# A change to a kernel

A Trainium2 kernel in Tile for eight cores. Each change is traced through the code before it is run; then its result is given, and at the end why.

## The inputs

From the reference program:

~~~python
D_MODEL = 1024
BATCH = 1
SEQ = 1024
DEPTH = 1
ATTN_HEADS = 8
HEAD_DIM = 64
ATTN_WIDTH = ATTN_HEADS * HEAD_DIM
CONV_WIDTH = D_MODEL - ATTN_WIDTH
CONV_KERNEL = 31
D_FF = 2816
FFN_KERNEL = 3
BLOCK_Q = 128
IN_WIDTH = 3 * ATTN_WIDTH + 2 * CONV_WIDTH
EPS = 1e-6
kernel_name = "hybrid_stickbreak_conformer_convffn"
_drawn_inputs = setup_float32
def setup_float32(seed: int = 0) -> dict:
    key = jax.random.key(0)
    ks = jax.random.split(key, 16)
    f32 = jnp.float32
    out_scale = (2.0 * DEPTH) ** -0.5
    def nrm(k, shape, s):
        return jax.random.normal(k, shape, f32) * s
    return {
        "x": jax.random.normal(ks[0], (BATCH, SEQ, D_MODEL), f32),
        "norm1_g": 1.0 + nrm(ks[1], (DEPTH, D_MODEL), 0.02),
        "w_in": nrm(ks[2], (DEPTH, D_MODEL, IN_WIDTH), D_MODEL ** -0.5),
        "q_norm_g": 1.0 + nrm(ks[3], (DEPTH, HEAD_DIM), 0.02),
        "k_norm_g": 1.0 + nrm(ks[4], (DEPTH, HEAD_DIM), 0.02),
        "conv_dw_w": nrm(ks[5], (DEPTH, CONV_KERNEL, CONV_WIDTH), CONV_KERNEL ** -0.5),
        "conv_dw_b": nrm(ks[6], (DEPTH, CONV_WIDTH), 0.01),
        "conv_ln_g": 1.0 + nrm(ks[7], (DEPTH, CONV_WIDTH), 0.02),
        "conv_ln_b": nrm(ks[8], (DEPTH, CONV_WIDTH), 0.01),
        "w_out": nrm(ks[9], (DEPTH, D_MODEL, D_MODEL), D_MODEL ** -0.5 * out_scale),
        "norm2_g": 1.0 + nrm(ks[10], (DEPTH, D_MODEL), 0.02),
        "w_up": nrm(ks[11], (DEPTH, D_MODEL, 2 * D_FF), D_MODEL ** -0.5),
        "ffn_dw_w": nrm(ks[12], (DEPTH, FFN_KERNEL, D_FF), FFN_KERNEL ** -0.5),
        "ffn_dw_b": nrm(ks[13], (DEPTH, D_FF), 0.01),
        "w_down": nrm(ks[14], (DEPTH, D_FF, D_MODEL), D_FF ** -0.5 * out_scale),
    }
def setup_float32(seed=0):
    import zlib
    import numpy as np
    out = dict(_drawn_inputs(seed))
    spreads = {}
    factors = {'norm1_g': 5.309,
     'q_norm_g': 8.0,
     'k_norm_g': 8.0,
     'conv_dw_b': 8.0,
     'conv_ln_g': 22.666,
     'conv_ln_b': 46.503,
     'norm2_g': 5.506,
     'ffn_dw_b': 32.201}
    for name, (base, spread) in spreads.items():
        noise = np.random.default_rng([zlib.crc32(name.encode()), seed]).standard_normal(out[name].shape)
        drawn = base * np.exp(spread * noise) if base else spread * noise
        out[name] = __import__('jax').numpy.asarray(drawn.astype(out[name].dtype))
    for name, factor in factors.items():
        out[name] = (out[name] * factor).astype(out[name].dtype)
    return out
def setup_inputs():
    return {k: jnp.asarray(v).astype(jnp.bfloat16) for k, v in setup_float32(0).items()}
~~~

## The kernel

This version passes the check below. Lines that stand in the diff are not repeated here, as marked.

~~~python
# ... lines 1 to 3 stand in the diff
from concourse.libnrt import get_dma_mask_from_physical, logical_to_physical_core_id, CoreAddress
BF = mybir.dt.bfloat16
F32 = mybir.dt.float32
I32 = mybir.dt.int32
ALU = mybir.AluOpType
ACTF = mybir.ActivationFunctionType
ET = mybir.EngineType
GROUPS = [list(range(8))]
EPS = 1e-6
S = 1024
# ... lines 14 to 19 stand in the diff
            "conv_dw_b": (None, ("core_a", "core_b", "hbm"))}
def _constants():
    eye = np.eye(128, dtype=np.float32)
    t = np.arange(128)
    neg = np.where(t[None, :] >= t[:, None], -1e30, 0.0).astype(np.float32)
    m512 = np.full((128, 128), 1.0 / 512, np.float32)
# ... lines 26 to 32 stand in the diff
    x = ins["x"]
    pid = nc.sync.partition_id()
    cdram = nc.inline_tensor(_constants(), name="ktable")
# ... lines 36 to 150 stand in the diff
            pt = mm_bank([128, 8, 128], BF)
# ... lines 152 to 158 stand in the diff
            else:
                nc.scalar.copy(dst, pt[:])
                nc.vector.scalar_tensor_tensor(junk[:], xs[i][:], 1.0, xs[i][:], ALU.mult, ALU.mult,
                                               accum_out=ss[:, i:i + 1])
        def proj_qk(h):
            c = slice(h * 4, h * 4 + 4)
            nc.vector.tensor_scalar(ms[:, c, 2], ss[:, c], 1.0 / D, EPS, ALU.mult, ALU.add)
# ... lines 166 to 172 stand in the diff
                nc.tensor.matmul(pm[:, j, :], lhsT=sq[:, j * 128:(j + 1) * 128], rhs=halfm, start=True, stop=True)
            nc.vector.scalar_tensor_tensor(ms[:, c, 0:2], ms[:, c, 2:3].to_broadcast([128, 4, 2]), EPS, pm[:],
                                           ALU.mult, ALU.add)
            rsqrt(nc.vector, rs[:, c, :], ms[:, c, :], rt[:, c, :])
            nc.vector.tensor_copy(rsb[:, c, :], rs[:, c, :])
            prr = mm_bank([128, 512])
            for w in range(2):
                for j in range(4):
# ... lines 181 to 187 stand in the diff
        def proj_v(h):
            pv = mm_bank([128, 4, 64])
            for j in range(4):
                for k in range(8):
                    nc.tensor.matmul(pv[:, j, :], lhsT=xT[h][:, k, j * 128:(j + 1) * 128], rhs=wg[:, k, 128:192],
                                     start=(k == 0), stop=(k == 7))
            for j in range(4):
                i = h * 4 + j
                nc.vector.tensor_scalar(V[i][:], pv[:, j, :], rs[:, i, 2:3], None, ALU.mult)
        def proj_ab(h):
            prb = mm_bank([128, 512])
            for j in range(4):
# ... lines 200 to 231 stand in the diff
                nc.tensor.matmul(z[:, 0:w], lhsT=qT[h][:, (i % 4) * 128:(i % 4) * 128 + 128], rhs=kT[c][:, 0:w],
                                 start=True, stop=(c != h))
# ... lines 234 to 402 stand in the diff
~~~

## The check

Each version is built for the chip and then run in the instruction-level simulator with its race detector on. The run must end, and the outputs must be finite and agree with the reference within bounds. A version can fail by a data race, a semaphore race, a deadlock, NaN or inf, wrong values, a read of memory that it has not written, or a refusal by the build. The simulator fills memory that was never written with NaN and refuses most reads of bytes that still belong to an earlier tile. Tile gives a tile its slot at its first write; tiles of one tag take their slots in the order in which the code first writes them, while other ready work may be reordered; a deadlock over slots is found when the kernel is built. The race detector takes semaphore waits and drains, with what follows from them, as order. Queue order serves between TensorE's matmuls and transposes, except in the row-tile case below; on another engine it does not order a compute instruction's write after an earlier compute instruction's read, whatever the distance. It also counts as data races, when nothing orders them, two engines on one PSUM bank and 32-partition quadrant, reads included; two matmuls from different row tiles of one tiling mode into one bank and quadrant; and two Pool instructions in which different Q7 cores both read or both write the same 16 partitions, the cores being counted from each operand's start partition. A wait on an engine's compute instruction covers its earlier compute instructions. Most reads of SBUF or PSUM bytes last written under another tensor's name are refused, padding included.

## Change 1, to the kernel above

~~~diff
--- before.py
+++ after.py
@@ -1,3 +1,4 @@
+from contextlib import ExitStack
 import numpy as np
 import ml_dtypes
 from concourse import mybir, bass
@@ -14,6 +15,7 @@
 D = 1024
 DFF = 2816
 NF = DFF // 128
+DEPTH = 3
 T = 130
 def input_shard_spec():
     return {"conv_dw_w": (None, None, ("core_a", "core_b", "hbm")),
@@ -26,7 +28,7 @@
     m1024 = np.full((128, 128), 1.0 / 1024, np.float32)
     i2 = np.concatenate([np.eye(64), np.eye(64)], 0).astype(np.float32)
     half = np.stack([t < 64, t >= 64], 1).astype(np.float32) / 64.0
-    return np.concatenate([eye, neg, m512, m1024, i2, half], 1).astype(ml_dtypes.bfloat16)
+    return np.concatenate([eye, half, neg, i2, m512, m1024], 1).astype(ml_dtypes.bfloat16)
 def kernel(tc, ins, outs):
     nc = tc.nc
     out = outs[0]
@@ -36,115 +38,134 @@
     fl = np.ones((8, 128), np.float32)
     fl[0] = 0.0
     fdram = nc.inline_tensor(fl, name="kflag")
-    from contextlib import ExitStack
+    def after(a, b):
+        tc.add_manual_dep(a.ins, b.ins.name,
+                          mybir.DependencyInfo(mybir.DependencyClass.Sync, mybir.DependencyReason.DATA),
+                          reason="order")
     with tc.sbuf_pool(name="sb", bufs=1) as sb, tc.psum_pool(name="ps", bufs=1) as ps, ExitStack() as stk:
-        early = ExitStack()
-        ep = early.enter_context(tc.sbuf_pool(name="ep", bufs=1))
-        rot = early.enter_context(tc.sbuf_pool(name="rot", bufs=2))
+        e0s, e1s, e2s = ExitStack(), ExitStack(), ExitStack()
+        e0 = e0s.enter_context(tc.sbuf_pool(name="e0", bufs=1))
+        e1 = e1s.enter_context(tc.sbuf_pool(name="e1", bufs=1))
         def mm_bank(shape, dt=F32):
             return ps.tile(shape, dt, tag="mm", bufs=3, name="mmb")
-        cst = sb.tile([128, 578], BF, name="cst")
-        nc.scalar.dma_start(out=cst[:], in_=cdram[:, :])
-        ident = cst[:, 0:128]
-        negm = cst[:, 128:256]
-        m512 = cst[:, 256:384]
-        m1024 = cst[:, 384:512]
-        i2 = cst[:, 512:576]
-        halfm = cst[:, 576:578]
         def rsqrt(eng, y, v, tmp):
             eng.tensor_scalar(y.bitcast(I32), v.bitcast(I32), -0.5, float(0x5F3759DF), ALU.mult, ALU.add)
             for _ in range(2):
                 eng.scalar_tensor_tensor(tmp, y, -0.5, y, ALU.mult, ALU.mult)
                 eng.tensor_tensor(tmp, tmp, v, ALU.mult)
                 eng.scalar_tensor_tensor(y, tmp, 1.5, y, ALU.add, ALU.mult)
-        wi = ep.tile([128, 8, 5, 64], BF, name="wi")
+        cst = sb.tile([128, 578], BF, name="cst")
+        xs = [e1.tile([128, 1024], BF, name=f"xs{i}") for i in range(8)]
+        wi = e1.tile([128, 8, 5, 64], BF, name="wi")
         w_in_v = ins["w_in"][0].rearrange("(k p) (s c) -> p k s c", p=128, s=5)
+        par = sb.tile([104, 128], BF, name="par")
+        par2 = sb.tile([34, 128], BF, name="par2")
+        def load_x(eng, i):
+            eng.dma_start(out=xs[i][:], in_=x[0, i * 128:(i + 1) * 128, :])
+        nc.scalar.dma_start(out=cst[:], in_=cdram[:, :])
+        load_x(nc.sync, 0)
+        nc.scalar.dma_start(out=par[0:8, :], in_=ins["norm1_g"][0].rearrange("(a b) -> a b", b=128))
+        load_x(nc.sync, 1)
+        nc.scalar.dma_start(out=par2[0:1, 0:64], in_=ins["q_norm_g"][:, :])
         for k in range(8):
             nc.sync.dma_start(out=wi[:, k], in_=w_in_v[:, k, :, bass.ds(pid * 64, 64)])
-        xs = []
-        for i in range(8):
-            xt = ep.tile([128, 1024], BF, name=f"xs{i}")
-            nc.sync.dma_start(out=xt[:], in_=x[0, i * 128:(i + 1) * 128, :])
-            xs.append(xt)
-        par = sb.tile([104, 128], BF, name="par")
-        nc.scalar.dma_start(out=par[0:8, :], in_=ins["norm1_g"][0].rearrange("(a b) -> a b", b=128))
-        par2 = sb.tile([50, 128], BF, name="par2")
-        nc.scalar.dma_start(out=par2[0:1, 0:64], in_=ins["q_norm_g"][:, :])
+            if k in (1, 4):
+                load_x(nc.scalar, 2 + (k > 1))
         nc.scalar.dma_start(out=par2[0:1, 64:128], in_=ins["k_norm_g"][:, :])
-        for hh in range(2):
-            cs = slice(hh * 64, hh * 64 + 64)
-            nc.gpsimd.dma_start(out=par2[1:2, cs], in_=ins["conv_dw_b"][:, :])
-            nc.gpsimd.dma_start(out=par2[2:33, cs], in_=ins["conv_dw_w"][0])
-            nc.gpsimd.dma_start(out=par2[33:41, cs], in_=ins["conv_ln_g"][0].rearrange("(a b) -> a b", b=64))
-            nc.gpsimd.dma_start(out=par2[41:49, cs], in_=ins["conv_ln_b"][0].rearrange("(a b) -> a b", b=64))
-        nc.gpsimd.dma_start(out=par2[49:50, :], in_=ins["norm2_g"][0:1, 0:128])
-        nc.scalar.dma_start(out=par[8:16, :], in_=ins["norm2_g"][0].rearrange("(a b) -> a b", b=128))
+        for i in range(4, 8):
+            load_x(nc.sync, i)
+        nc.gpsimd.dma_start(out=par2[1:2, :].rearrange("a (h c) -> a h c", h=2),
+                            in_=ins["conv_dw_b"][:, :].unsqueeze(1).to_broadcast([1, 2, 64]))
+        nc.gpsimd.dma_start(out=par2[2:33, :].rearrange("a (h c) -> a h c", h=2),
+                            in_=ins["conv_dw_w"][0].unsqueeze(1).to_broadcast([31, 2, 64]))
+        nc.gpsimd.dma_start(out=par2[33:34, :], in_=ins["norm2_g"][0:1, 0:128])
+        nc.gpsimd.dma_start(out=par[8:16, :], in_=ins["norm2_g"][0].rearrange("(a b) -> a b", b=128))
         nc.gpsimd.dma_start(out=par[16:82, :], in_=ins["ffn_dw_w"][0].rearrange("k (a b) -> (k a) b", b=128))
         nc.gpsimd.dma_start(out=par[82:104, :], in_=ins["ffn_dw_b"][0].rearrange("(a b) -> a b", b=128))
+        lnp = sb.tile([128, 2, 4], BF, name="lnp")
+        nc.gpsimd.dma_start(out=lnp[:, 0], in_=ins["conv_ln_g"][0].rearrange("(p a) -> p a", a=4))
+        nc.gpsimd.dma_start(out=lnp[:, 1], in_=ins["conv_ln_b"][0].rearrange("(p a) -> p a", a=4))
+        ident = cst[:, 0:128]
+        halfm = cst[:, 128:130]
+        negm = cst[:, 130:258]
+        i2 = cst[:, 258:322]
+        m512 = cst[:, 322:450]
+        m1024 = cst[:, 450:578]
         flag = sb.tile([128, 1], F32, name="flag")
         nc.sync.dma_start(out=flag[:], in_=fdram[bass.ds(pid, 1), :].rearrange("a p -> p a"))
         xo = sb.tile([128, 1024], BF, name="xo")
         nc.sync.dma_start(out=xo[:], in_=x[0, bass.ds(pid * 128, 128), :])
         xh = sb.tile([2, 1024], BF, name="xh")
         nc.sync.dma_start(out=xh[:], in_=x[0, bass.ds(((pid + 7) % 8) * 128 + 126, 2), :])
-        wo = sb.tile([128, 8, 1024], BF, name="wo")
-        for hh in range(2):
-            nc.sync.dma_start(out=wo[hh * 64:hh * 64 + 64],
-                              in_=ins["w_out"][0, hh * 512:hh * 512 + 512, :].rearrange("(r p) n -> p r n", p=64))
+        bulk = []
+        def bulk_load(o, i):
+            b = nc.sync.dma_start(out=o, in_=i)
+            if len(bulk) >= DEPTH:
+                after(b, bulk[-DEPTH])
+            bulk.append(b)
+        wo = sb.tile([128, 2, 4, 1024], BF, name="wo")
+        for hh in (1, 0):
+            w_out_v = ins["w_out"][0, hh * 512:hh * 512 + 512, :].rearrange("(p a) n -> p a n", a=4)
+            for b in range(2):
+                bulk_load(wo[:, hh, 2 * b:2 * b + 2], w_out_v[:, 2 * b:2 * b + 2])
         wu = []
-        wd = []
         w_up_v = ins["w_up"][0].rearrange("(k p) n -> p k n", p=128)
         w_dn_v = ins["w_down"][0].rearrange("(f p) n -> p f n", p=128)
         def load_up(pool, g):
-            wg_ = (sb if g == 9 else pool).tile([128, 8, 256], BF, name=f"wug{g}")
+            wg_ = pool.tile([128, 8, 256], BF, name=f"wug{g}")
             wv_ = pool.tile([128, 8, 256], BF, name=f"wuv{g}")
-            nc.sync.dma_start(out=wg_[:], in_=w_up_v[:, :, g * 256:g * 256 + 256])
-            nc.sync.dma_start(out=wv_[:], in_=w_up_v[:, :, DFF + g * 256:DFF + g * 256 + 256])
+            bulk_load(wg_[:], w_up_v[:, :, g * 256:g * 256 + 256])
+            bulk_load(wv_[:], w_up_v[:, :, DFF + g * 256:DFF + g * 256 + 256])
             wu.append((wg_, wv_))
-        for g in range(9):
+        for g in range(10):
             load_up(sb, g)
-        pp = mm_bank([128, 104], BF)
-        nc.tensor.transpose(pp[:], par[:], ident[0:104, 0:104])
+        wg = e0.tile([128, 8, 320], BF, name="wg")
         pcol = sb.tile([128, 104], F32, name="pcol")
-        nc.vector.tensor_copy(pcol[:], pp[:])
-        g1 = pcol[:, 0:8]
+        pcol2 = sb.tile([128, 34], F32, name="pcol2")
+        gqk = sb.tile([128, 1], F32, name="gqk")
+        g1c = sb.tile([128, 8], F32, name="g1c")
+        wtab = sb.tile([128, 16, 2], F32, name="wtab")
+        cmat = e0.tile([128, 32, 64], BF, name="cmat")
+        nc.gpsimd.memset(wtab[:], 0.0)
         g2 = pcol[:, 8:16]
         fw = pcol[:, 16:82].rearrange("p (k f) -> p k f", k=3)
         fb = pcol[:, 82:104]
-        pp2 = mm_bank([128, 50], BF)
-        nc.tensor.transpose(pp2[:], par2[:], ident[0:50, 0:50])
-        pcol2 = sb.tile([128, 50], F32, name="pcol2")
-        nc.vector.tensor_copy(pcol2[:], pp2[:])
-        gqk = sb.tile([128, 1], F32, name="gqk")
-        nc.vector.tensor_scalar(gqk[0:64], pcol2[0:64, 0:1], 0.125, None, ALU.mult)
-        nc.vector.tensor_copy(gqk[64:128], pcol2[64:128, 0:1])
         cb = pcol2[:, 1:2]
-        lng = pcol2[:, 33:41]
-        lnb = pcol2[:, 41:49]
-        wg = ep.tile([128, 8, 320], BF, name="wg")
-        for k in range(8):
-            nc.vector.tensor_scalar(wg[:, k, :], wi[:, k].rearrange("p s c -> p (s c)"), g1[:, k:k + 1], None, ALU.mult)
-        wtab = sb.tile([128, 16, 2], F32, name="wtab")
-        nc.vector.memset(wtab[:], 0.0)
-        cw = pcol2[:, 2:33]
-        nc.vector.tensor_copy(wtab[0:64, :, 0], cw[0:64, 0:31:2])
-        nc.vector.tensor_copy(wtab[0:64, 1:16, 1], cw[0:64, 1:31:2])
-        nc.vector.tensor_copy(wtab[64:128, 0:15, 0], cw[64:128, 1:31:2])
-        nc.vector.tensor_copy(wtab[64:128, :, 1], cw[64:128, 0:31:2])
-        cmat = ep.tile([128, 32, 64], BF, name="cmat")
-        nc.gpsimd.tensor_tensor(
-            cmat[:], i2.unsqueeze(1).to_broadcast([128, 32, 64]),
-            wtab[:].rearrange("p a b -> p (a b)").unsqueeze(2).to_broadcast([128, 32, 64]), ALU.mult)
+        def fold_g1():
+            pg = mm_bank([128, 8], BF)
+            nc.tensor.transpose(pg[:], par[0:8, :], ident[0:8, 0:8])
+            nc.vector.tensor_copy(g1c[:], pg[:])
+            for k in range(8):
+                eng = nc.vector if k % 2 == 0 else nc.gpsimd
+                eng.tensor_scalar(wg[:, k, :], wi[:, k].rearrange("p s c -> p (s c)"), g1c[:, k:k + 1], None, ALU.mult)
+        def conv_params():
+            pp2 = mm_bank([128, 34], BF)
+            nc.tensor.transpose(pp2[:], par2[:], ident[0:34, 0:34])
+            nc.vector.tensor_copy(pcol2[:], pp2[:])
+            nc.vector.tensor_scalar(gqk[0:64], pcol2[0:64, 0:1], 0.125, None, ALU.mult)
+            nc.vector.tensor_copy(gqk[64:128], pcol2[64:128, 0:1])
+            cw = pcol2[:, 2:33]
+            nc.gpsimd.tensor_copy(wtab[0:64, :, 0], cw[0:64, 0:31:2])
+            nc.gpsimd.tensor_copy(wtab[0:64, 1:16, 1], cw[0:64, 1:31:2])
+            nc.gpsimd.tensor_copy(wtab[64:128, 0:15, 0], cw[64:128, 1:31:2])
+            nc.gpsimd.tensor_copy(wtab[64:128, :, 1], cw[64:128, 0:31:2])
+            nc.gpsimd.tensor_tensor(
+                cmat[:], i2.unsqueeze(1).to_broadcast([128, 32, 64]),
+                wtab[:].rearrange("p a b -> p (a b)").unsqueeze(2).to_broadcast([128, 32, 64]), ALU.mult)
+        def late_params():
+            pp = mm_bank([128, 104], BF)
+            nc.tensor.transpose(pp[:], par[:], ident[0:104, 0:104])
+            nc.vector.tensor_copy(pcol[:], pp[:])
         ss = sb.tile([128, 8], F32, name="ss")
         ms = sb.tile([128, 8, 3], F32, name="ms")
         rs = sb.tile([128, 8, 3], F32, name="rs")
         rt = sb.tile([128, 8, 3], F32, name="rt")
         rsb = sb.tile([128, 8, 3], BF, name="rsb")
-        xT = [ep.tile([128, 8, 512], BF, name=f"xT{h}") for h in range(2)]
-        qT = [ep.tile([64, 512], BF, name=f"qT{h}") for h in range(2)]
-        kT = [ep.tile([64, 512], BF, name=f"kT{h}") for h in range(2)]
-        V = [ep.tile([128, 64], BF, name=f"V{i}") for i in range(8)]
-        cph = ep.tile([128, 15 + 512], BF, name="cph")
+        xT = [e0.tile([128, 8, 512], BF, name=f"xT{h}") for h in range(2)]
+        qT = [e0.tile([64, 512], BF, name=f"qT{h}") for h in range(2)]
+        kT = [e0.tile([64, 512], BF, name=f"kT{h}") for h in range(2)]
+        V = [e0.tile([128, 64], BF, name=f"V{i}") for i in range(8)]
+        cph = e0.tile([128, 15 + 512], BF, name="cph")
         nc.gpsimd.memset(cph[:, 0:15], 0.0)
         def load_tile(i):
             h = i // 4
@@ -152,7 +173,7 @@
             for k in range(8):
                 nc.tensor.transpose(pt[:, k, :], xs[i][:, k * 128:(k + 1) * 128], ident)
             dst = xT[h][:, :, (i % 4) * 128:(i % 4) * 128 + 128]
-            junk = rot.tile([128, 1024], BF, name="junk")
+            junk = e1.tile([128, 1024], BF, tag="junk", bufs=2, name="junk")
             if i % 2 == 0:
                 nc.vector.tensor_copy(dst, pt[:])
                 nc.scalar.activation(junk[:], xs[i][:], ACTF.Square, accum_out=ss[:, i:i + 1])
@@ -166,7 +187,7 @@
             pq = mm_bank([128, 512])
             for k in range(8):
                 nc.tensor.matmul(pq[:], lhsT=wg[:, k, 0:128], rhs=xT[h][:, k, :], start=(k == 0), stop=(k == 7))
-            sq = rot.tile([128, 512], BF, name="sq")
+            sq = e0.tile([128, 512], BF, tag="sq", bufs=1, name="sq")
             nc.scalar.activation(sq[:], pq[:], ACTF.Square)
             pm = mm_bank([128, 4, 2])
             for j in range(4):
@@ -181,7 +202,7 @@
                     nc.tensor.matmul(prr[w * 64:w * 64 + 64, j * 128:(j + 1) * 128],
                                      lhsT=rsb[:, h * 4 + j, w:w + 1].to_broadcast([128, 64]),
                                      rhs=ident, start=True, stop=True)
-            rr = rot.tile([128, 512], F32, name="rr")
+            rr = e0.tile([128, 512], F32, tag="rr", bufs=2, name="rr")
             nc.scalar.activation(rr[:], prr[:], ACTF.Copy, scale=gqk[:, 0:1])
             nc.vector.tensor_tensor(qT[h][:], pq[0:64], rr[0:64], ALU.mult)
             nc.vector.tensor_tensor(kT[h][:], pq[64:128], rr[64:128], ALU.mult)
@@ -200,32 +221,47 @@
                 i = h * 4 + j
                 nc.tensor.matmul(prb[:, j * 128:(j + 1) * 128], lhsT=rsb[:, i, 2:3].to_broadcast([128, 128]),
                                  rhs=ident, start=True, stop=True)
-            rb = rot.tile([128, 512], F32, name="rb")
+            rb = e0.tile([128, 512], F32, tag="rr", bufs=2, name="rb")
             nc.scalar.copy(rb[:], prb[:])
             pab = mm_bank([128, 512])
             for k in range(8):
                 nc.tensor.matmul(pab[:], lhsT=wg[:, k, 192:320], rhs=xT[h][:, k, :], start=(k == 0), stop=(k == 7))
-            ab = rot.tile([128, 512], BF, name="ab")
+            ab = e0.tile([128, 512], BF, tag="ab", bufs=2, name="ab")
             nc.vector.tensor_tensor(ab[:], pab[:], rb[:], ALU.mult)
-            sg = rot.tile([64, 512], BF, name="sg")
+            sg = e0.tile([64, 512], BF, tag="sg", bufs=2, name="sg")
             nc.scalar.activation(sg[:], ab[64:128, :], ACTF.Sigmoid)
             for p in range(2):
-                nc.vector.tensor_tensor(cph[p * 64:p * 64 + 64, 15 + h * 256:15 + h * 256 + 256],
+                nc.gpsimd.tensor_tensor(cph[p * 64:p * 64 + 64, 15 + h * 256:15 + h * 256 + 256],
                                         ab[0:64, p::2], sg[:, p::2], ALU.mult)
         snd_a = sb.tile([64, 8, T], BF, name="snd_a")
-        snd_c = sb.tile([128, 8, T], BF, name="snd_c")
+        snd_c = sb.tile([64, 8, T], BF, name="snd_c")
         nc.gpsimd.memset(snd_a[:, 0, 0:2], 0.0)
-        nc.gpsimd.memset(snd_c[64:128, 0, 0:2], 0.0)
-        Pt = []
-        for i in range(8):
-            p_ = ep.tile([128, 128 * (i + 1) + 2], BF, name=f"Pt{i}")
-            nc.gpsimd.memset(p_[:, 128 * (i + 1) + 1:128 * (i + 1) + 2], 1.0)
-            Pt.append(p_)
+        nc.gpsimd.memset(snd_c[:, 0, 0:2], 0.0)
+        rca = sb.tile([128, 4, T], BF, name="rca")
+        rcc = sb.tile([128, 4, T], BF, name="rcc")
+        for i in range(2):
+            load_tile(i)
+        fold_g1()
+        for i in range(2, 4):
+            load_tile(i)
+        conv_params()
+        proj_qk(0)
+        proj_v(0)
+        for i in range(4, 8):
+            load_tile(i)
+        e1s.close()
+        e2 = e2s.enter_context(tc.sbuf_pool(name="e2", bufs=1))
+        NP = 3
+        Pt = [e2.tile([128, 1028], F32, name=f"Pt{i}") for i in range(NP)]
+        for p_ in Pt:
+            nc.gpsimd.memset(p_[:, 0:1], 1.0)
+        count = [0]
         def attend(i):
             W = 128 * (i + 1)
             h = i // 4
-            beta = rot.tile([128, 1024], BF, name="beta")
-            keep = rot.tile([128, 1024], F32, name="keep")
+            P = Pt[count[0] % NP]
+            count[0] += 1
+            keep = e2.tile([128, 1024], F32, tag="keep", bufs=2, name="keep")
             for c in range(h + 1):
                 w = min(512, W - c * 512)
                 z = ps.tile([128, 512], F32, tag="z", bufs=3, name="z")
@@ -234,169 +270,175 @@
                 if c == h:
                     nc.tensor.matmul(z[:, w - 128:w], lhsT=ident, rhs=negm, start=False, stop=True)
                 nc.scalar.activation(keep[:, c * 512:c * 512 + w], z[:, 0:w], ACTF.Sigmoid, scale=-1.0)
-                nc.scalar.activation(beta[:, c * 512:c * 512 + w], z[:, 0:w], ACTF.Sigmoid)
-            P = Pt[i]
-            nc.vector.tensor_tensor_scan(P[:, 1:W + 1][:, ::-1], keep[:, 0:W][:, ::-1], keep[:, 0:W][:, ::-1], 1.0,
-                                         ALU.mult, ALU.bypass)
-            wt = rot.tile([128, 1024], BF, name="wt")
-            nc.vector.tensor_tensor(wt[:, 0:W], beta[:, 0:W], P[:, 2:W + 2], ALU.mult)
+            kr = keep[:, 0:W][:, ::-1]
+            nc.vector.tensor_tensor_scan(P[:, 1:W + 1], kr, kr, 1.0, ALU.mult, ALU.bypass)
+            wt = e2.tile([128, 1024], BF, tag="wt", bufs=2, name="wt")
+            eng = nc.gpsimd
+            eng.tensor_tensor(wt[:, 0:W], P[:, 0:W][:, ::-1], P[:, 1:W + 1][:, ::-1], ALU.subtract)
             pt = ps.tile([128, 8, 128], BF, tag="wt", bufs=2, name="ptw")
             for j in range(i + 1):
                 nc.tensor.transpose(pt[:, j, :], wt[:, j * 128:(j + 1) * 128], ident)
-            WT = rot.tile([128, 8, 128], BF, name="WT")
+            WT = e2.tile([128, 8, 128], BF, tag="WT", bufs=2, name="WT")
             nc.scalar.copy(WT[:, 0:i + 1, :], pt[:, 0:i + 1, :])
             po = mm_bank([64, 128])
             for j in range(i + 1):
                 nc.tensor.matmul(po[:], lhsT=V[j][:], rhs=WT[:, j, :], start=(j == 0), stop=(j == i))
             nc.vector.tensor_copy(snd_a[:, i, 2:T], po[:])
             if i < 7:
-                nc.gpsimd.tensor_copy(snd_a[:, i + 1, 0:2], snd_a[:, i, 128:130])
-        for i in range(4):
-            load_tile(i)
-        proj_qk(0)
-        proj_v(0)
-        for i in range(4, 8):
-            load_tile(i)
+                nc.vector.tensor_copy(snd_a[:, i + 1, 0:2], po[:, 126:128])
+        attend(2)
         proj_qk(1)
         proj_v(1)
+        attend(3)
         proj_ab(0)
         proj_ab(1)
+        attend(7)
         pc = mm_bank([128, 512])
         for m in range(16):
             nc.tensor.matmul(pc[:], lhsT=cmat[:, 2 * m:2 * m + 2, :].rearrange("p a b -> p (a b)"),
                              rhs=cph[:, m:m + 512], start=(m == 0), stop=(m == 15))
         for q in range(2):
-            nc.scalar.activation(snd_c[64:128, :, 2 + q:T:2], pc[q * 64:q * 64 + 64, :].rearrange("p (a b) -> p a b", a=8),
+            nc.scalar.activation(snd_c[:, :, 2 + q:T:2], pc[q * 64:q * 64 + 64, :].rearrange("p (a b) -> p a b", a=8),
                                  ACTF.Identity, bias=cb[q * 64:q * 64 + 64])
-        nc.gpsimd.tensor_copy(snd_c[64:128, 1:8, 0:2], snd_c[64:128, 0:7, 128:130])
-        mixT = sb.tile([128, 8, T], BF, name="mixT")
-        rc = sb.tile([128, 8, T], BF, name="rc")
-        with tc.collective(replica_groups=GROUPS, shared_outs=[rc[64:128]], sems=1) as cc:
-            inc = cc.remote_dma_broadcast_einops(rc[64:128], snd_c[64:128], remote_sem=cc.sems[0],
-                                                 rearrange="R p S f -> S p R f")
-            cc.wait_inc(cc.sems[0], inc, acquire=[rc[64:128]])
-        for i in (0, 1, 2, 3, 7, 6, 5, 4):
-            attend(i)
-        with tc.collective(replica_groups=GROUPS, shared_outs=[mixT[0:64]], sems=1) as cc:
-            inc = cc.remote_dma_broadcast_einops(mixT[0:64], snd_a[:], remote_sem=cc.sems[0],
-                                                 rearrange="R p S f -> S p R f")
-            cc.wait_inc(cc.sems[0], inc, acquire=[mixT[0:64]])
-        early.close()
+        nc.gpsimd.tensor_copy(snd_c[:, 1:8, 0:2], snd_c[:, 0:7, 128:130])
+        with tc.collective(replica_groups=GROUPS, shared_outs=[rcc[:]], sems=1) as cc:
+            inc = cc.remote_dma_broadcast_einops(rcc[:], snd_c[:], remote_sem=cc.sems[0],
+                                                 rearrange="R (p a) S f -> S (R p) a f", sizes=dict(a=4))
+            cc.wait_inc(cc.sems[0], inc, acquire=[rcc[:]])
+        attend(6)
+        attend(5)
+        late_params()
+        attend(4)
+        lnf = sb.tile([128, 2, 4], F32, name="lnf")
+        nc.gpsimd.tensor_copy(lnf[:], lnp[:])
+        pmu = mm_bank([128, T])
+        for a in range(4):
+            nc.tensor.matmul(pmu[:], lhsT=m512, rhs=rcc[:, a, :], start=(a == 0), stop=(a == 3))
+        xc = sb.tile([128, 4, T], BF, name="xc")
+        nc.vector.tensor_tensor(xc[:], rcc[:], pmu[:].unsqueeze(1).to_broadcast([128, 4, T]), ALU.subtract)
+        xq = sb.tile([128, 4, T], BF, name="xq")
+        nc.gpsimd.tensor_tensor(xq[:], xc[:], xc[:], ALU.mult)
+        pva = mm_bank([128, T])
+        for a in range(4):
+            nc.tensor.matmul(pva[:], lhsT=m512, rhs=xq[:, a, :], start=(a == 0), stop=(a == 3))
+        lv = sb.tile([128, 3, T], F32, name="lv")
+        nc.vector.tensor_scalar(lv[:, 0], pva[:], EPS, None, ALU.add)
+        rsqrt(nc.vector, lv[:, 2], lv[:, 0], lv[:, 1])
+        yn = xq
+        nc.gpsimd.tensor_tensor(yn[:], xc[:], lv[:, 2].unsqueeze(1).to_broadcast([128, 4, T]), ALU.mult)
+        ysg = xc
+        mixc = sb.tile([128, 4, T], BF, name="mixc")
+        for a in range(4):
+            nc.scalar.activation(ysg[:, a], yn[:, a], ACTF.Sigmoid, scale=lnf[:, 0, a:a + 1], bias=lnf[:, 1, a:a + 1])
+            nc.gpsimd.tensor_scalar(mixc[:, a], yn[:, a], lnf[:, 0, a:a + 1], lnf[:, 1, a:a + 1], ALU.mult, ALU.add)
+        nc.gpsimd.tensor_tensor(mixc[:], mixc[:], ysg[:], ALU.mult)
+        attend(1)
+        attend(0)
+        with tc.collective(replica_groups=GROUPS, shared_outs=[rca[:]], sems=1) as cc:
+            inc = cc.remote_dma_broadcast_einops(rca[:], snd_a[:], remote_sem=cc.sems[0],
+                                                 rearrange="R (p a) S f -> S (R p) a f", sizes=dict(a=4))
+            cc.wait_inc(cc.sems[0], inc, acquire=[rca[:]])
+        base = sb.tile([128, 8, T], F32, name="base")
+        for d in range(8):
+            dc = slice(d * 128, d * 128 + 128)
+            px = mm_bank([128, T])
+            for a in range(4):
+                nc.tensor.matmul(px[:], lhsT=wo[:, 1, a, dc], rhs=mixc[:, a, :], start=(a == 0), stop=False)
+            nc.tensor.matmul(px[:, 0:2], lhsT=xh[:, dc], rhs=ident[0:2, 0:2], start=False, stop=False)
+            nc.tensor.matmul(px[:, 2:T], lhsT=xo[:, dc], rhs=ident, start=False, stop=True)
+            nc.vector.tensor_copy(base[:, d], px[:])
+        e2s.close()
+        e0s.close()
         late = stk.enter_context(tc.sbuf_pool(name="late", bufs=1))
-        rot = stk.enter_context(tc.sbuf_pool(name="rot2", bufs=2))
-        for g in range(9, 11):
-            load_up(late, g)
-        for g in range(NF // 2):
-            wd_ = late.tile([128, 2, 1024], BF, name=f"wd{g}")
-            nc.sync.dma_start(out=wd_[:], in_=w_dn_v[:, 2 * g:2 * g + 2, :])
-            wd.append(wd_)
-        hi = slice(64, 128)
-        pmu = mm_bank([128, T])
-        for r in range(8):
-            nc.tensor.matmul(pmu[:], lhsT=m512[hi, :], rhs=rc[hi, r, :], start=(r == 0), stop=(r == 7))
-        mu = late.tile([128, T], F32, name="mu")
-        nc.scalar.copy(mu[hi], pmu[hi])
-        xc = late.tile([128, 8, T], BF, name="xc")
-        nc.gpsimd.tensor_tensor(xc[hi], rc[hi], mu[hi].unsqueeze(1).to_broadcast([64, 8, T]), ALU.subtract)
-        xq = late.tile([128, 8, T], BF, name="xq")
-        nc.gpsimd.tensor_tensor(xq[hi], xc[hi], xc[hi], ALU.mult)
-        pva = mm_bank([128, T])
-        for r in range(8):
-            nc.tensor.matmul(pva[:], lhsT=m512[hi, :], rhs=xq[hi, r, :], start=(r == 0), stop=(r == 7))
-        lr = late.tile([128, T], F32, name="lr")
-        lv = late.tile([128, 2, T], F32, name="lv")
-        nc.vector.tensor_scalar(lv[hi, 0], pva[hi], EPS, None, ALU.add)
-        rsqrt(nc.vector, lr[hi], lv[hi, 0], lv[hi, 1])
-        yn = xq
-        nc.gpsimd.tensor_tensor(yn[hi], xc[hi], lr[hi].unsqueeze(1).to_broadcast([64, 8, T]), ALU.mult)
-        yv = late.tile([128, 8, T], BF, name="yv")
-        for r in range(8):
-            nc.gpsimd.tensor_scalar(yv[hi, r, :], yn[hi, r, :], lng[hi, r:r + 1], lnb[hi, r:r + 1], ALU.mult, ALU.add)
-        ysg = xc
-        nc.scalar.activation(ysg[hi], yv[hi], ACTF.Sigmoid)
-        nc.gpsimd.tensor_tensor(mixT[hi], yv[hi], ysg[hi], ALU.mult)
+        load_up(late, 10)
+        wd = [late.tile([128, NF, 512], BF, name=f"wd{c}") for c in range(2)]
+        for c in range(2):
+            for f0 in range(0, NF, 4):
+                f1 = min(NF, f0 + 4)
+                bulk_load(wd[c][:, f0:f1], w_dn_v[:, f0:f1, c * 512:c * 512 + 512])
+        x2 = late.tile([128, 8, T], F32, name="x2")
         x2b = late.tile([128, 8, T], BF, name="x2b")
-        x2g = late.tile([128, 8, T], F32, name="x2g")
-        x2q = rc
+        x2q = late.tile([128, 8, T], BF, name="x2q")
         pms = ps.tile([128, T], F32, tag="wt", bufs=2, name="pms")
         for d in range(8):
             dc = slice(d * 128, d * 128 + 128)
             px = mm_bank([128, T])
-            for r in range(8):
-                nc.tensor.matmul(px[:], lhsT=wo[:, r, dc], rhs=mixT[:, r, :], start=(r == 0), stop=False)
-            nc.tensor.matmul(px[:, 0:2], lhsT=xh[:, dc], rhs=ident[0:2, 0:2], start=False, stop=False)
-            nc.tensor.matmul(px[:, 2:T], lhsT=xo[:, dc], rhs=ident, start=False, stop=True)
-            nc.scalar.activation(x2q[:, d, :], px[:], ACTF.Square)
-            nc.vector.tensor_scalar(x2g[:, d, :], px[:], g2[:, d:d + 1], None, ALU.mult)
-            nc.vector.tensor_copy(x2b[:, d, :], px[:])
-            nc.tensor.matmul(pms[:], lhsT=m1024, rhs=x2q[:, d, :], start=(d == 0), stop=(d == 7))
-        r2 = late.tile([128, T], F32, name="r2")
-        rv = late.tile([128, 2, T], F32, name="rv")
+            for a in range(4):
+                nc.tensor.matmul(px[:], lhsT=wo[:, 0, a, dc], rhs=rca[:, a, :], start=(a == 0), stop=(a == 3))
+            nc.vector.tensor_tensor(x2[:, d], px[:], base[:, d], ALU.add)
+            nc.scalar.activation(x2q[:, d], x2[:, d], ACTF.Square)
+            nc.gpsimd.tensor_copy(x2b[:, d], x2[:, d])
+        for d in range(8):
+            nc.tensor.matmul(pms[:], lhsT=m1024, rhs=x2q[:, d], start=(d == 0), stop=(d == 7))
+        rv = late.tile([128, 3, T], F32, name="rv")
         nc.vector.tensor_scalar(rv[:, 0], pms[:], EPS, None, ALU.add)
-        rsqrt(nc.vector, r2[:], rv[:, 0], rv[:, 1])
+        rsqrt(nc.vector, rv[:, 2], rv[:, 0], rv[:, 1])
         hT = [late.tile([128, T], BF, name=f"hT{d}") for d in range(8)]
         for d in range(8):
-            nc.vector.tensor_tensor(hT[d][:], x2g[:, d, :], r2[:], ALU.mult)
+            nc.vector.scalar_tensor_tensor(hT[d][:], x2[:, d], g2[:, d:d + 1], rv[:, 2], ALU.mult, ALU.mult)
+        PIECES = ((0, 512), (512, 256), (768, 256))
         po = [ps.tile([128, 512], F32, tag="wt", bufs=2, name=f"po{c}") for c in range(2)]
-        ev = [late.tile([128, 8, 512], BF, name=f"ev{c}") for c in range(2)]
-        for c in range(2):
-            nc.gpsimd.memset(ev[c][:].rearrange("p a b -> p (a b)").bitcast(F32), 0.0)
+        po.append(mm_bank([128, 512]))
+        ev = [late.tile([128, 8, n], BF, name=f"ev{c}") for c, (_, n) in enumerate(PIECES)]
+        so = [late.tile([128, n], BF, name=f"so{c}") for c, (_, n) in enumerate(PIECES)]
+        for e in ev:
+            nc.gpsimd.memset(e[:].rearrange("p a b -> p (a b)").bitcast(F32), 0.0)
         acts = []
         def down(c, f):
-            nc.tensor.matmul(po[c][:], lhsT=acts[f][:], rhs=wd[f // 2][:, f % 2, c * 512:c * 512 + 512],
+            o, n = PIECES[c]
+            nc.tensor.matmul(po[c][:, 0:n], lhsT=acts[f][:], rhs=wd[o // 512][:, f, o % 512:o % 512 + n],
                              start=(f == 0), stop=False)
         def resid(c):
-            for d in range(4):
-                nc.tensor.matmul(po[c][:, d * 128:d * 128 + 128], lhsT=x2b[:, c * 4 + d, 2:T], rhs=ident,
-                                 start=False, stop=(d == 3))
-        def finish(c):
-            so = late.tile([128, 512], BF, name=f"so{c}")
-            nc.scalar.copy(so[:, 0:256], po[c][:, 0:256])
-            nc.vector.tensor_copy(so[:, 256:512], po[c][:, 256:512])
-            with tc.collective(replica_groups=GROUPS, shared_outs=[ev[c][:]], sems=3, alternate_barrier_sems=True) as cc:
+            o, n = PIECES[c]
+            for d in range(n // 128):
+                nc.tensor.matmul(po[c][:, d * 128:d * 128 + 128], lhsT=x2b[:, o // 128 + d, 2:T], rhs=ident,
+                                 start=False, stop=(d == n // 128 - 1))
+        with tc.collective(replica_groups=GROUPS, shared_outs=[e[:] for e in ev], sems=5,
+                           alternate_barrier_sems=True) as cc:
+            def finish(c):
+                o, n = PIECES[c]
+                nc.scalar.copy(so[c][:, 0:n // 2], po[c][:, 0:n // 2])
+                nc.vector.tensor_copy(so[c][:, n // 2:n], po[c][:, n // 2:n])
                 for arm in tc.SwitchCoreId([ET.Pool], n=512):
                     r = arm.logical % 8
                     me = arm.pa
                     node = arm.logical // 128
-                    base = (arm.logical - r) % 128
-                    tgt = logical_to_physical_core_id(base, node)
+                    first = (arm.logical - r) % 128
+                    tgt = logical_to_physical_core_id(first, node)
                     ta = CoreAddress.from_physical(tgt)
-                    cc.remote_dma(ev[c][:, r, :], so[:], remote_sem=cc.sems[1 + c], pid=ta.pnc, routing_id=ta.rid,
+                    cc.remote_dma(ev[c][:, r, :], so[c][:], remote_sem=cc.sems[2 + c], pid=ta.pnc, routing_id=ta.rid,
                                   dma_engine_mask=get_dma_mask_from_physical(me.phys, tgt))
                     if r == 0:
                         tot = 0
                         for q in range(8):
-                            src = logical_to_physical_core_id(base + q, node)
+                            src = logical_to_physical_core_id(first + q, node)
                             tot += bin(get_dma_mask_from_physical(src, me.phys)).count("1")
-                        cc.wait_inc(cc.sems[1 + c], tot, acquire=[ev[c][:]])
-            nc.sync.dma_start(out=out[0].rearrange("(r p) n -> p r n", p=128)[:, :, c * 512:c * 512 + 512], in_=ev[c][:])
-        for f in range(NF):
-            fs = slice((f % 2) * 128, (f % 2) * 128 + 128)
-            wgt, wvt = wu[f // 2]
-            gv = ps.tile([128, 512], F32, tag="z", bufs=3, name="gv")
-            for k in range(8):
-                nc.tensor.matmul(gv[:, 0:T], lhsT=wgt[:, k, fs], rhs=hT[k][:], start=(k == 0), stop=(k == 7))
-            for k in range(8):
-                nc.tensor.matmul(gv[:, 256:384], lhsT=wvt[:, k, fs], rhs=hT[k][:, 2:T], start=(k == 0), stop=(k == 7))
-            gt = rot.tile([128, T], F32, name="gt")
-            nc.scalar.copy(gt[:], gv[:, 0:T])
-            nc.vector.tensor_scalar(gt[:, 0:2], gt[:, 0:2], flag[:, 0:1], None, ALU.mult)
-            t1 = rot.tile([128, 128], F32, name="t1")
-            nc.vector.tensor_scalar(t1[:], gt[:, 0:128], fw[:, 0, f:f + 1], fb[:, f:f + 1], ALU.mult, ALU.add)
-            t2 = t1
-            nc.vector.scalar_tensor_tensor(t2[:], gt[:, 1:129], fw[:, 1, f:f + 1], t1[:], ALU.mult, ALU.add)
-            t3 = rot.tile([128, 128], F32, name="t3")
-            nc.vector.scalar_tensor_tensor(t3[:], gt[:, 2:130], fw[:, 2, f:f + 1], t2[:], ALU.mult, ALU.add)
-            sl = t3
-            nc.scalar.activation(sl[:], t3[:], ACTF.Silu)
-            a = late.tile([128, 128], BF, name=f"act{f}")
-            nc.vector.tensor_tensor(a[:], gv[:, 256:384], sl[:], ALU.mult)
-            acts.append(a)
-        for f in range(NF):
-            down(0, f)
-        resid(0)
-        finish(0)
-        for f in range(NF):
-            down(1, f)
-        resid(1)
-        finish(1)
+                        cc.wait_inc(cc.sems[2 + c], tot, acquire=[ev[c][:]])
+                nc.sync.dma_start(out=out[0].rearrange("(r p) n -> p r n", p=128)[:, :, o:o + n], in_=ev[c][:])
+            for f in range(NF):
+                fs = slice((f % 2) * 128, (f % 2) * 128 + 128)
+                wgt, wvt = wu[f // 2]
+                gv = ps.tile([128, 512], F32, tag="z", bufs=3, name="gv")
+                for k in range(8):
+                    nc.tensor.matmul(gv[:, 0:T], lhsT=wgt[:, k, fs], rhs=hT[k][:], start=(k == 0), stop=(k == 7))
+                for k in range(8):
+                    nc.tensor.matmul(gv[:, 256:384], lhsT=wvt[:, k, fs], rhs=hT[k][:, 2:T], start=(k == 0),
+                                     stop=(k == 7))
+                gt = late.tile([128, T], F32, tag="gt", bufs=2, name="gt")
+                nc.scalar.copy(gt[:], gv[:, 0:T])
+                nc.vector.tensor_scalar(gt[:, 0:2], gt[:, 0:2], flag[:, 0:1], None, ALU.mult)
+                t1 = late.tile([128, 128], F32, tag="t1", bufs=2, name="t1")
+                nc.vector.tensor_scalar(t1[:], gt[:, 0:128], fw[:, 0, f:f + 1], fb[:, f:f + 1], ALU.mult, ALU.add)
+                nc.vector.scalar_tensor_tensor(t1[:], gt[:, 1:129], fw[:, 1, f:f + 1], t1[:], ALU.mult, ALU.add)
+                t3 = late.tile([128, 128], F32, tag="t3", bufs=2, name="t3")
+                nc.vector.scalar_tensor_tensor(t3[:], gt[:, 2:130], fw[:, 2, f:f + 1], t1[:], ALU.mult, ALU.add)
+                sl = late.tile([128, 128], F32, tag="sl", bufs=2, name="sl")
+                nc.scalar.activation(sl[:], t3[:], ACTF.Silu)
+                a = late.tile([128, 128], BF, name=f"act{f}")
+                nc.vector.tensor_tensor(a[:], gv[:, 256:384], sl[:], ALU.mult)
+                acts.append(a)
+            for c in range(3):
+                for f in range(NF):
+                    down(c, f)
+                resid(c)
+                finish(c)
~~~

### Trace

1. The diff in order.
   - The constant table is re-ordered, with matching `cst` slices. `DEPTH = 3` and `after` are added.
   - Pools `ep`/`rot` become `e0`, `e1`, `e2`. Loads are re-ordered; `bulk_load` chains sync DMAs.
   - `wo` becomes `[128, 2, 4, 1024]`, and ten `load_up` groups go to `sb` (before: nine and a half).
   - Parameter folding moves into functions. `snd_c` is 64 partitions; `rca` and `rcc` are `[128, 4, T]`.
   - `attend` runs 2, 3, 7, 6, 5, 4, 1, 0 and uses a difference of products. The conv half's norm and `base` move ahead of `late`.
   - `late` holds group 10, `wd` as two tiles, `x2` and a new `sl`. The output goes out in three pieces under one collective with `sems=5`.

2. Constants. The concatenation is eye 128, half 2, neg 128, i2 64, m512 128, m1024 128. The edges are 128, 130, 258, 322, 450, 578, and the slices name exactly these.

3. Does the new weight formula hold? With `P[0]=1`, the scan over `kr` gives `P[k]` = product of the last k keeps. At column j, `P[:, 0:W][:, ::-1]` is `P[W-1-j]` and `P[:, 1:W+1][:, ::-1]` is `P[W-j]`. Their difference is `P[W-1-j]*(1-keep[j])`, which is beta times the old product. For i=0, W=128: column 127 gives `P[0]-P[1]`. For i=7, W=1024: index 1024 lies inside 1028 columns. The values agree.

4. Are the attention inputs ready? `attend(2)` follows `proj_qk(0)` and `proj_v(0)`, and needs qT[0], kT[0] and V[0..2]. `attend(7)` follows both projections. `Pt` rotates over three tiles, each with column 0 set by the memset and never overwritten, because the scan starts at column 1. The halo now comes from `po[:, 126:128]` on VectorE, which may read PSUM. Halo column 0 is zeroed by memset, and i=0..6 fill 1..7.

5. Channel layout. `"R (p a) S f -> S (R p) a f"` with a=4 places source channel 4p+a of core R at partition 16R+p, that is global channel 4(16R+p)+a. `lnp` with `"(p a) -> p a"` and `w_out_v` with the same split use this index. `pmu` sums 4 slices over 128 partitions, so 512 channels at weight 1/512. This is consistent.

6. Engine legality. `xc` on VectorE takes one PSUM input, `pmu`; `x2` takes `px` from PSUM and `base` from SBUF. The Pool operations in `fold_g1`, `conv_params`, `xq`, `yn` and `x2b` touch SBUF only. PSUM tags are mm 3, z 3, wt 2: eight banks. The third `po` is an `mm` bank taken after the last `px`, and no later `mm_bank` call follows.

7. SBUF space in the early phase, in bytes per partition, padded to 32. `sb` is:
   - cst 1184, par 256, par2 256, lnp 32, flag 32, xo 2048, xh 2048: 5856
   - wo 2·4·1024·2 = 16384: 22240
   - wu 10·2·8·256·2 = 81920: 104160
   - pcol 416, pcol2 160, gqk 32, g1c 32, wtab 128: 104928
   - ss 32, ms/rs/rt 288, rsb 64: 105312
   - snd_a 2080, snd_c 2080, rca 1056, rcc 1056: 111584
   - lnf 32, xc 1056, xq 1056, lv 1568, mixc 1056, base 4160: 120512

   `e0` is about 41000 and `e2` about 28700, so this phase is near 190200. The Trainium skill gives 224 KiB less 16 KiB of DMA scratch, about 208 KiB or 212992 bytes, so it fits.

8. Does the late phase fit too? `sb` stays open for the whole kernel while `late` is open. `late` is:
   - wug10 and wuv10 8192; wd 2·22·512·2 = 45056: 53248
   - x2 4160, x2b 2080, x2q 2080, rv 1568: 63136
   - hT 8·288 = 2304: 65440
   - ev 8192+4096+4096 = 16384: 81824
   - so 1024+512+512 = 2048: 83872
   - gt 2·544 = 1088, t1 1024, t3 1024, sl 1024: 88032
   - act 22·256 = 5632: 93664

   The sum is 120512 + 93664 = 214176, which exceeds 212992 by 1184.

9. Is that limit real for this allocator? The same count for the passing version: `sb` 109536 (77824 of it in wu; mixT and rc 4160), and `late` with `rot2` 103072 (wu rest 12288, wd 45056, norm tiles 8384, x2b and x2g 6240, r2 and rv 1600, hT 2304, ev 16384, so 2048, act 5632, rot2 3136). The total is 212608, 384 under 212992. Its early phase, `sb` plus ep 62752 plus rot 38912, is 211200. Both fit the limit, and the early phase is tight enough to explain why only half of group 9 stood in `sb`. The count therefore agrees with the known pass.

10. Could padding hide the excess? Dropping the 32-byte rounding saves about 28 on cst, 224 on hT, 48 on gt and some 200 elsewhere, roughly 500 in all. The excess shrinks but stays positive. Distinct names with `bufs=1` hold distinct slots in `late`, and `base`, `mixc`, `rca` and `snd_a` remain in `sb`, which is not closed before `late`. Tiles of 64 partitions (`snd_a`, `snd_c`) still reserve bytes on all partitions. Nothing printed returns 1184 bytes.

11. Remaining places. `bulk_load` makes load n wait on load n-3. Group 10 and `wd` need space freed when `e2s` and `e0s` close, and that work depends only on earlier loads, so no cycle appears. On Pool, `cph` has a memset over all partitions in columns 0:15 and later products starting at partition 64 in columns 15 on; the bytes are disjoint, and whether core ownership alone is counted there stays a minor doubt. In the last collective, pieces use `sems[2+c]` = 2, 3, 4 of five, one per piece, so no wait shares a count.

12. Weighing. Arithmetic, layout and engine placement hold. The late-phase space is over by about 1.2 KB under the limit that the passing version just meets. It would be met at the build, before any race can be seen, on every schedule. The remaining doubt is the exact allocator limit, known only as about 208 KiB. The forecast is a build refusal for lack of SBUF space.

Verdict before the run: the build refuses it (chance of passing: 30 in 100).

### Result

The version was refused by the build.

~~~text
ValueError: Not enough space for pool "late" with 91.46875 kb per partition, max_allocated=0 in MemoryType.SB. There was 90.15625 kb per partition left
Pool allocated at kernel.py:399
~~~

## Trying a fix

Step 8 found this fault: its 93664 bytes for `late` are the message's 91.46875 kb, and the 90.15625 kb left are 92320, so 1344 are missing. `lv`, 1568 bytes padded, is last read before `e0s.close()`, so `e0` can hold it instead of `sb`.

~~~diff
--- before.py
+++ after.py
@@ -322,5 +322,5 @@
         for a in range(4):
             nc.tensor.matmul(pva[:], lhsT=m512, rhs=xq[:, a, :], start=(a == 0), stop=(a == 3))
-        lv = sb.tile([128, 3, T], F32, name="lv")
+        lv = e0.tile([128, 3, T], F32, name="lv")
         nc.vector.tensor_scalar(lv[:, 0], pva[:], EPS, None, ALU.add)
         rsqrt(nc.vector, lv[:, 2], lv[:, 0], lv[:, 1])
~~~

The space left for `late` becomes 93888 bytes against 93664, a margin of 224. The early phase keeps its total near 190200, and `lv` has no reader after `e0` closes, so no slot cycle arises. The refusal came before any run. A hidden race may remain: the Pool writes to `wtab` and `cph` from partition 64 follow Pool memsets from partition 0, and the Q7 cores differ. Chance of passing: 58 in 100.

The patched version passed the check.

The run confirms that the move of `lv` makes `late` fit: the patched version builds and passes, though not run on a chip. This cures the fault and gives up no part of the change. A tile of `late` placed on the bytes of `lv` now waits for the last read of `lv`, which the code writes before `e0s.close()`. The margin is thin, 224 bytes by the message's figure. `mixc`, last read before `e0s.close()`, could move to `e0` as well for more room; no run tested that.

## Why change 1 failed

The deciding rule is the message's: a pool must fit in the bytes per partition left by the pools still open. The Trainium skill's usable figure of about 208 KiB agrees with it. Before the change, the tiles of the conv half's norm stood in `late`, no `base` stood in `sb`, and the sum stayed just under the limit.

On a chip. The build refuses this version, so no program exists and nothing reaches a chip.

On a chip. The build refuses this version, so no program exists and nothing reaches a chip.

The trace in hindsight. Step 8 decided it: its total for `late` equals the message's exactly. Its excess of 1184 understates the reported shortfall by 160 bytes, which lie in the space left: the printed tiles give 92480.

Step 9 took the limit from "about 208 KiB" and the passing version's 212608, an inference; less the same 160 bytes that version would still have 224 to spare, so its fit stands.

Step 12's remaining doubt, the exact allocator limit, is settled as far as this case needs by the message. Step 11's view that the load chain has no cycle is settled by the patched version, which keeps those lines and passes; of its doubt over `cph` on Pool the pass shows only that those lines bring no report here.

To carry over. When a change moves arrays into a pool that stays open for the whole kernel, add up in padded bytes that pool and every pool opened later beside it, and look for an array whose last read comes before the later pool opens: it can stand in a pool that closes by then.
